# Two residual layers: gated linear recurrence, then sparse attention, then normalisation

A Trainium2 kernel in Tile, and a series of changes to it. Each change is traced through the code, then its result is given.

The kernel streams weight pieces through the `raws` pool, splits each into a high and a low float32r part on ScalarE and VectorE, and `mm3` accumulates three products per block into `main` or `aux` PSUM banks. The first layer builds its recurrence scores in `scores_of` over eight doubling levels, and the second computes compressed, selected and windowed attention in `attend`. Work that follows a finished chunk is written as Python generators in `steps`; `advance` takes one step of each in list order, so it interleaves with the streaming. Tiles of one tag share the slots of their pool: four PSUM banks for `aux`, and one slot per tag in `hg`. Tile derives the semaphores from the accesses to each tile, and a slot passes on only when all accesses to its earlier tile are done.

## The inputs

The reference program's inputs, by name, type and shape:

~~~text
x: float32 [1, 256, 2048]
norm_gains: float32 [2, 2048]
final_gain: float32 [2048]
rel_bias: float32 [32, 16]
hgrn_lb: float32 [3, 2048]
hgrn_w_in: float32 [1, 2048, 8192]
hgrn_head_gain: float32 [1, 128]
hgrn_w_out: float32 [1, 2048, 2048]
nsa_w_in: float32 [1, 2048, 7216]
nsa_pe_k: float32 [1, 32, 128]
nsa_pe_v: float32 [1, 32, 128]
nsa_phi_k_w1: float32 [1, 4096, 128]
nsa_phi_k_b1: float32 [1, 128]
nsa_phi_k_w2: float32 [1, 128, 128]
nsa_phi_v_w1: float32 [1, 4096, 128]
nsa_phi_v_b1: float32 [1, 128]
nsa_phi_v_w2: float32 [1, 128, 128]
nsa_w_out: float32 [1, 2048, 2048]
~~~

## The kernel

This version passes the check below. Parts that the changes do not touch are left out, as marked.

~~~python
from contextlib import ExitStack
import concourse.bass as bass
import concourse.tile as tile
from concourse import mybir
from concourse._compat import with_exitstack
from concourse.masks import make_identity
F32 = mybir.dt.float32
F32R = mybir.dt.float32r
I32 = mybir.dt.int32
U32 = mybir.dt.uint32
AF = mybir.ActivationFunctionType
ALU = mybir.AluOpType
AX = mybir.AxisListType
P = 128
D = 2048
S = 256
KT = D // P
NH = 16
HD = 128
G = 4
EPS = 1e-6
NEG = -1e30
PIECE = 1024
RAW_BUFS = 6
SPLIT_BUFS = 4
LOAD_AHEAD = 8
SPLIT_AHEAD = 4
BIAS_BUFS = 2
SILU_SLOT = (2, 1, 2, 0)
CMP_BLOCK = 32
CMP_STRIDE = 16
NCMP = (S - CMP_BLOCK) // CMP_STRIDE + 1
QSCALE = HD ** -0.5
BUCKETS = 32
T5_LO = [0, 1, 2, 3, 4, 5, 6, 7, 8, 9, 10, 11, 12, 13, 14, 15]
T5_LO += [min(n for n in range(16, 129) if n ** 16 >= 16 ** 16 * 8 ** k) for k in range(16)]
C_Q, C_KC, C_VC, C_KS, C_VS, C_KW, C_VW, C_GATE, C_Z = 0, 2048, 2560, 3072, 3584, 4096, 4608, 5120, 5168
@with_exitstack
def kernel_body(ctx: ExitStack, tc: tile.TileContext, x, norm_gains, final_gain, rel_bias,
# ... lines 40 to 45 left out
    const = ctx.enter_context(tc.tile_pool(name="const", bufs=1))
    dram = ctx.enter_context(tc.tile_pool(name="dram", bufs=1, space=bass.MemoryType.DRAM))
    raws = ctx.enter_context(tc.tile_pool(name="raws", bufs=RAW_BUFS))
    splits = ctx.enter_context(tc.tile_pool(name="splits", bufs=SPLIT_BUFS))
    psm = ctx.enter_context(tc.tile_pool(name="psm", bufs=4, space=bass.MemoryType.PSUM))
    psa = ctx.enter_context(tc.tile_pool(name="psa", bufs=4, space=bass.MemoryType.PSUM))
    ypool = ctx.enter_context(tc.tile_pool(name="ypool", bufs=1))
    ctx.enter_context(tc.manual_schedule())
    def main_bank():
        return psm.tile([P, 512], F32, tag="main", name="mainps")
    def aux_bank():
        return psa.tile([P, 512], F32, tag="aux", name="auxps")
    gn = const.tile([32, P], F32, name="gn")
    nc.scalar.dma_start(gn, norm_gains.rearrange("a (h d) -> (a h) d", d=P))
    ident = const.tile([P, P], F32, name="ident")
    make_identity(nc, ident)
    nc.scalar.activation(ident[:, 0:1], ident[:, 0:1], AF.Identity)
    mhalf = const.tile([P, 8], F32, name="mhalf")
    nc.gpsimd.memset(mhalf, -0.5)
    def rstd_of(dst, ssq, n):
        nc.gpsimd.tensor_scalar(dst, ssq, 1.0 / n, EPS, op0=ALU.mult, op1=ALU.add)
        nc.gpsimd.tensor_tensor(dst, dst, mhalf[:, :dst.shape[-1]], op=ALU.pow)
    def bcast_rows(dst, scaled, rstd):
        yield
        tp = aux_bank()
        for tt in range(2):
            nc.tensor.transpose(tp[:, tt * P:(tt + 1) * P], rstd[:, tt:tt + 1].to_broadcast([P, P]), ident)
        yield
        nc.vector.tensor_copy(dst, tp[:, :S])
        nc.vector.tensor_scalar(scaled, tp[:, :S], QSCALE, None, op0=ALU.mult)
# ... lines 76 to 79 left out
    def per_piece(ncols):
        return max(1, PIECE // ncols)
    def add_own(load, fn, done=None):
        plan.append((dict(load=load, fn=fn, done=done, before=None), None, bool(done)))
    def add_chunk(w, c0, ncols, kind, src, done=None, before=None, late=False, extra=None, cuts=None):
        n = max(1, PIECE // ncols)
        if cuts is None:
            cuts = [list(range(k, min(k + n, KT))) for k in range(0, KT, n)]
        ch = dict(w=w, c0=c0, n=ncols, kind=kind, src=src, done=done, before=before, late=late)
        for i, kts in enumerate(cuts):
            plan.append((ch, kts, i == len(cuts) - 1))
            for more in (extra or {}).get(i, ()):
                more()
    def emit_load(i):
        ch, kts, _ = plan[i]
        raw = raws.tile([P, PIECE], F32, tag="raw", name="raw")
        if ch is None or "load" in ch:
            (kts if ch is None else ch["load"])(raw)
            return raw
        n = ch["n"]
        nc.sync.dma_start(raw[:, :len(kts) * n].rearrange("p (k c) -> p k c", c=n),
                          ch["w"][kts[0] * P:(kts[-1] + 1) * P, ch["c0"]:ch["c0"] + n]
                          .rearrange("(k p) c -> p k c", p=P))
        return raw
    def emit_hi(i):
        ch, kts, _ = plan[i]
        raw = loaded.pop(i)
        if ch is None:
            return None
        m = PIECE if kts is None else len(kts) * ch["n"]
        hi = splits.tile([P, PIECE], F32R, tag="hi", name="hi")
        nc.scalar.copy(hi[:, :m], raw[:, :m])
        return raw, hi
    def emit_lo(i):
        ch, kts, _ = plan[i]
        if ch is None:
            return
        m = PIECE if kts is None else len(kts) * ch["n"]
        raw, hi = parts[i]
        lo = splits.tile([P, PIECE], F32R, tag="lo", name="lo")
        nc.vector.tensor_sub(lo[:, :m], raw[:, :m], hi[:, :m].bitcast(F32))
        if kts is None:
            parts[i] = hi, lo
            return
        parts[i] = [t[:, :m].rearrange("p (k c) -> p k c", c=ch["n"]) for t in (hi, lo)]
    def mm3(dst, ah, al, bh, bl, first, last):
        for n, (a, b) in enumerate(((ah, bh), (ah, bl), (al, bh))):
            nc.tensor.matmul(dst, a, b, start=first and n == 0, stop=last and n == 2, skip_group_check=True)
    def emit_products(i, between=None):
        ch, kts, last = plan[i]
        if kts is None:
            ch["fn"](*parts.pop(i))
            return
        n = ch["n"]
        ah, al = ch["src"]
        if kts[0] == 0:
            if ch["kind"] == "t":
                ch["ps"] = [main_bank() for _ in range(n // 256)]
            elif 2 * n <= 512 and not ch["late"]:
                ps = main_bank()
                ch["ps"] = [ps[:, :n], ps[:, n:2 * n]]
            else:
                ch["ps"] = [main_bank()[:, :n] for _ in range(2)]
            ch["one"] = ch["kind"] == "n" and 2 * n <= 512 and not ch["late"]
            ch["held"] = []
        def feature_major(k, hv, lv):
            for f in range(n // P):
                fs = slice(f * P, (f + 1) * P)
                mm3(ch["ps"][f // 2][:, (f % 2) * S:(f % 2 + 1) * S], hv[:, fs], lv[:, fs],
                    ah[:, k, :], al[:, k, :], k == 0 and f % 2 == 0, k == KT - 1)
        def token_major(k, hv, lv, tts):
            for tt in tts:
                ts = slice(tt * P, (tt + 1) * P)
                mm3(ch["ps"][tt], ah[:, k, ts], al[:, k, ts], hv, lv, k == 0 and (tt == 0 or not ch["one"]),
                    k == KT - 1)
        hv, lv = parts.pop(i)
        if ch["late"] and kts[0] * n >= PIECE:
            ch["held"] += [(k, hv[:, j], lv[:, j]) for j, k in enumerate(kts)]
            if last:
                for tt in range(2):
                    for k, h, l in ch["held"]:
                        token_major(k, h, l, (tt,))
                    ch["late"](tt, ch["ps"][tt])
            return
        for j, k in enumerate(kts):
            if ch["kind"] == "t":
                feature_major(k, hv[:, j], lv[:, j])
            else:
                token_major(k, hv[:, j], lv[:, j], (0, 1))
            if j == 0 and between:
                between()
    def run(gen, delay=0):
        def late():
            for _ in range(2 * delay):
                yield
            yield from gen
        steps.append(late())
    def advance():
        for g in list(steps):
            try:
                next(g)
            except StopIteration:
                steps.remove(g)
    def drain():
        while steps:
            advance()
    def beyond(i, ahead):
        while ahead > 0 and i < len(plan):
            ahead -= plan[i][0] is not None
            i += 1
        return i
    def prefetch(i, ahead):
        n = len(plan)
        while state["hi"] < beyond(i, ahead):
            parts[state["hi"]] = emit_hi(state["hi"])
            state["hi"] += 1
        while state["lo"] < beyond(i, ahead - 1):
            emit_lo(state["lo"])
            state["lo"] += 1
        while state["load"] < min(n, i + LOAD_AHEAD, state["lo"] + RAW_BUFS):
            loaded[state["load"]] = emit_load(state["load"])
            state["load"] += 1
    def start_piece(i):
        while state["hi"] <= min(i, len(plan) - 1):
            j = state["hi"]
            ch, kts, _ = plan[j]
            if ch and ch["before"]:
                ch["before"](kts)
            prefetch(j, 1)
            while state["lo"] <= j:
                emit_lo(state["lo"])
                state["lo"] += 1
            prefetch(j, 0)
    def flush():
        start_piece(2)
        finished = None
        for i, (ch, kts, last) in enumerate(plan):
            starting = ch is not None and ch["before"]
            if ch is not None:
                if finished:
# ... lines 220 to 230 left out
    x1_dram = dram.tile([S, D], F32, name="x1_dram")
    brev_dram = dram.tile([P, NH, 384], F32, name="brev_dram")
    ctxs = {n: ExitStack() for n in ("xg", "start")}
    xgp = ctxs["xg"].enter_context(tc.tile_pool(name="xgp", bufs=1))
    xh = xgp.tile([P, KT, S], F32R, name="xh")
    xl = xgp.tile([P, KT, S], F32R, name="xl")
    yh = ypool.tile([P, KT, S], F32R, name="yh")
    yl = ypool.tile([P, KT, S], F32R, name="yl")
    rstd0 = const.tile([P, 2], F32, name="rstd0")
    rstd1 = const.tile([P, 2], F32, name="rstd1")
    rbc = const.tile([P, S], F32, name="rbc")
    rbcq = const.tile([P, S], F32, name="rbcq")
    pcol = const.tile([P, 2, P], F32, name="pcol")
    gcol = const.tile([P, 32], F32, name="gcol")
    lb = const.tile([P, NH], F32, name="lb")
    oml = const.tile([P, NH], F32, name="oml")
    masks = const.tile([P, 6, 32], U32, name="masks")
    rowmask = const.tile([P, 1], F32, name="rowmask")
# ... lines 249 to 252 left out
    sp = ctxs["start"].enter_context(tc.tile_pool(name="start", bufs=1))
    xt = sp.tile([P, 2, D], F32, name="xt")
    ssqp = sp.tile([P, 2, 4], F32, name="ssqp")
    ssq = sp.tile([P, 2], F32, name="ssq")
    junk = sp.tile([P, 512], F32, name="junk")
    def load_x(c):
        cs = slice(c * 256, (c + 1) * 256)
        nc.sync.dma_start(xt[:, :, cs], x_rows[:, cs].rearrange("(t p) c -> p t c", p=P))
    def split_x(kts):
        if kts[0] % 2:
            return
# ... lines 264 to 276 left out
    def norm_x():
        for _ in range(3):
            yield
        for c in range(4):
            for tt in range(2):
                nc.scalar.activation(junk, xt[:, tt, c * 512:(c + 1) * 512], AF.Square,
                                     accum_out=ssqp[:, tt, c:c + 1])
                yield
                yield
        nc.vector.reduce_sum(ssq, ssqp, axis=AX.X)
        rstd_of(rstd0, ssq, D)
    prow = sp.tile([P, 2, P], F32, name="prow")
    brev = const.tile([NH, 384], F32, name="brev")
    rb = sp.tile([BUCKETS, NH], F32, name="rb")
    def setup():
        si = sp.tile([P, 32], I32, name="si")
        ti = sp.tile([P, 32], I32, name="ti")
        nc.gpsimd.iota(si, pattern=[[0, 32]], base=0, channel_multiplier=1)
        nc.gpsimd.iota(ti, pattern=[[1, 32]], base=0, channel_multiplier=0)
        pidx = sp.tile([P, 1], F32, name="pidx")
        nc.gpsimd.iota(pidx, pattern=[[0, 1]], base=0, channel_multiplier=1, allow_small_or_imprecise_dtypes=True)
        thr = sp.tile([P, 7, 32], F32, name="thr")
        for l in range(7):
            nc.gpsimd.memset(thr[:, l], float(2 ** l // 2))
        bk = sp.tile([BUCKETS, 256], F32, name="bk")
# ... lines 302 to 308 left out
        xi = sp.tile([P, 32], I32, name="xi")
        nc.vector.tensor_tensor(xi, si, ti, op=ALU.bitwise_xor)
        nc.vector.tensor_scalar(rowmask, pidx, float(CMP_BLOCK - 1), None, op0=ALU.is_ge)
        oneh = sp.tile([BUCKETS, 256], F32, name="oneh")
        nc.vector.tensor_scalar(oneh, bk, pidx[:BUCKETS], None, op0=ALU.is_equal)
        gt = sp.tile([P, 32], F32, name="gt")
        nc.vector.tensor_tensor(gt, ti, si, op=ALU.is_ge)
        xf = sp.tile([P, 32], F32, name="xf")
# ... lines 317 to 319 left out
        cg = sp.tile([P, 7, 32], F32, name="cg")
        nc.vector.tensor_tensor(cg, xf[:, None, :].to_broadcast([P, 7, 32]), thr, op=ALU.is_ge)
        nc.vector.tensor_mul(cg, cg, gt[:, None, :].to_broadcast([P, 7, 32]))
        mf = sp.tile([P, 6, 32], F32, name="mf")
# ... lines 324 to 329 left out
        for i in range(2):
            nc.tensor.transpose(pp[:, i * P:(i + 1) * P], prow[:, i, :], ident)
        nc.tensor.matmul(pp[:NH, 256:512], rb, oneh, start=True, stop=True)
        yield
        nc.vector.tensor_copy(pcol.rearrange("p a b -> p (a b)"), pp[:, :2 * P])
# ... lines 335 to 337 left out
        lbm = sp.tile([P, NH], F32, name="lbm")
        lbe = sp.tile([P, 3, NH], F32, name="lbe")
# ... lines 340 to 344 left out
        lbs = sp.tile([P, NH], F32, name="lbs")
# ... lines 346 to 351 left out
    def store_bias():
        for i in range(4):
            hs = slice(4 * i, 4 * i + 4)
            nc.gpsimd.dma_start(brev_dram[:, hs].rearrange("p h j -> h p j"),
                                brev[hs, None, :].to_broadcast([4, P, 384]))
            for _ in range(4):
                yield
    HG = {}
    def f_of(s, ps):
        for a in range(2):
            HG["F", a] = HG["pool"].tile([P, 512], F32, tag=f"Fg{a}", name="Fg")
            HG["K", a] = HG["pool"].tile([P, 512], F32, tag=f"Kg{a}", name="Kg")
            nc.vector.tensor_mul(pair(HG["K", a]), pair(ps[a]), rb2)
        yield
        yield
        for a in range(2):
            nc.scalar.activation(HG["F", a], HG["K", a], AF.Sigmoid)
            nc.scalar.activation(HG["K", a], HG["K", a], AF.Sigmoid, scale=-1.0)
            yield
            yield
        for a in range(2):
            Fg, Kg = HG["F", a], HG["K", a]
            for h in range(2):
                hs = slice(h * S, (h + 1) * S)
                c = 4 * s + 2 * a + h
                nc.vector.tensor_scalar(Fg[:, hs], Fg[:, hs], oml[:, c:c + 1], lb[:, c:c + 1],
                                        op0=ALU.mult, op1=ALU.add)
                nc.vector.tensor_scalar(Kg[:, hs], Kg[:, hs], oml[:, c:c + 1], None, op0=ALU.mult)
            yield
            yield
    def q_done(ps):
        for a in range(2):
            QQ = HG["pool"].tile([P, 2, 512], F32, tag=f"QQ{a}", name="QQ")
            nc.vector.tensor_mul(pair(QQ[:, 0]), pair(ps[a]), rbq2)
            HG["Q", a] = QQ
    def v_done(ps):
        vt = HG["pool"].tile([P, 2, 512], F32, tag="vt", name="vt")
        for tt in range(2):
            nc.scalar.activation(vt[:, tt], ps[tt], AF.Copy, scale=rstd0[:, tt:tt + 1])
        HG["v"] = vt
    def z_done(ps):
        sz = HG["pool"].tile([P, 2, 512], F32, tag="sz", name="sz")
        for tt in range(2):
            nc.scalar.activation(sz[:, tt], ps[tt], AF.Silu, scale=rstd0[:, tt:tt + 1])
        HG["z"] = sz
    def scores_of(a):
        Fg, Kg, QQ = HG["F", a], HG["K", a], HG["Q", a]
        ST, S32 = HG["ST", a], HG["S32", a]
        nc.vector.tensor_mul(QQ[:, 1], QQ[:, 0], Fg)
        TT = HG["pool"].tile([P, 512], F32, tag="TT", name="TT")
        T, off = Fg, 0
        yield
        bank = [aux_bank(), aux_bank(), None]
        lev = [b.rearrange("p (l j t) -> p l j t", l=4, j=4) for b in bank[:2]]
        for l, h in enumerate((1, 2, 4, 8, 16, 32, 64, 128)):
            if h <= 16:
                i0, i1 = (0, 2) if l == 0 else (l + 1, l + 2)
                dst = lev[i0 // 4]
                q0 = 0 if l == 0 else 1
                for j in range(4):
                    for b in range(4):
                        cs = slice(j * P + 32 * b, j * P + 32 * b + 32)
                        nc.tensor.matmul(dst[32 * b:32 * b + 32, i0 % 4:(i1 - 1) % 4 + 1, j, :], Kg[:, cs],
                                         QQ[:, q0:2, cs], start=True, stop=True, tile_position=(0, 32 * b))
            elif h == 32:
                for j in range(4):
                    for b in (0, 2):
                        c = j * P + 32 * b
                        nc.tensor.matmul(lev[1][32 * b:32 * b + 32, 2, j, :], Kg[:, c:c + 32],
                                         QQ[:, 1, c + 32:c + 64], start=True, stop=True, tile_position=(0, 32 * b))
            elif h == 64:
                bank[2] = aux_bank()
                for j in range(4):
                    nc.tensor.matmul(bank[2][0:64, j * 64:j * 64 + 64], Kg[:, j * P:j * P + 64],
                                     QQ[:, 1, j * P + 64:j * P + 128], start=True, stop=True)
            else:
                for hh in range(2):
                    nc.tensor.matmul(bank[2][:, 256 + hh * P:256 + (hh + 1) * P], Kg[:, hh * S:hh * S + P],
                                     QQ[:, 1, hh * S + P:(hh + 1) * S], start=True, stop=True)
            yield
            if h < 128:
                n = 512 // (2 * h)
                Tv = T.rearrange("p (n two) -> p n two", two=2)
                Qv = QQ[:, 1].rearrange("p (n two h) -> p n two h", two=2, h=h)
                Kv = Kg.rearrange("p (n two h) -> p n two h", two=2, h=h)
                nc.vector.tensor_mul(Qv[:, :, 1], Qv[:, :, 1], Tv[:, :, 0:1].to_broadcast([P, n, h]))
                nc.vector.tensor_mul(Kv[:, :, 0], Kv[:, :, 0], Tv[:, :, 1:2].to_broadcast([P, n, h]))
                if h < 64:
                    Tn = TT[:, off:off + n]
                    off += n
                    nc.vector.tensor_mul(Tn, Tv[:, :, 0], Tv[:, :, 1])
                    T = Tn
            if h == 8:
                for i in range(4):
                    nc.vector.copy_predicated(S32, masks[:, i, None, :].to_broadcast([P, 4, 32]), lev[0][:, i])
            elif h == 32:
                for i in range(4, 6):
                    nc.vector.copy_predicated(S32, masks[:, i, None, :].to_broadcast([P, 4, 32]), lev[1][:, i - 4])
                for b in (0, 2):
                    rs = slice(32 * b, 32 * b + 32)
                    nc.scalar.copy(ST[rs, :, 0:3:2, 32 * b + 32:32 * b + 64],
                                   lev[1][rs, 2].rearrange("p (h t) c -> p h t c", h=2))
                for b in range(4):
                    rs = slice(32 * b, 32 * b + 32)
                    nc.gpsimd.tensor_copy(ST[rs, :, 0:3:2, rs], S32[rs].rearrange("p (h t) c -> p h t c", h=2))
            elif h == 128:
                nc.scalar.copy(ST[0:64, :, 0:3:2, 64:128],
                               bank[2][0:64, 0:256].rearrange("p (h t c) -> p h t c", h=2, t=2))
                nc.vector.tensor_copy(ST[:, :, 1, :], bank[2][:, 256:512].rearrange("p (h c) -> p h c", h=2))
            yield
    def mix_of(s, a):
        hg = HG["pool"]
        ST, vt, sz = HG["ST", a], HG["v"], HG["z"]
        yield
        o = aux_bank()
        ov = o.rearrange("p (t h d) -> p t h d", t=2, h=2)
        for hh in range(2):
            vs = [vt[:, tt, (2 * a + hh) * P:(2 * a + hh + 1) * P] for tt in range(2)]
            nc.tensor.matmul(ov[:, 0, hh], ST[:, hh, 0], vs[0], start=True, stop=True)
            nc.tensor.matmul(ov[:, 1, hh], ST[:, hh, 1], vs[0], start=True, stop=False)
            nc.tensor.matmul(ov[:, 1, hh], ST[:, hh, 2], vs[1], start=False, stop=True)
        yield
        oss = hg.tile([P, 4], F32, tag="oss", name="oss")
        rs = hg.tile([P, 4], F32, tag="rs", name="rs")
        y = hg.tile([P, 2, 2, P], F32, tag=f"y{a}", name="y")
        for tt in range(2):
            for hh in range(2):
                nc.scalar.activation(y[:, tt, hh], ov[:, tt, hh], AF.Square,
                                     accum_out=oss[:, 2 * tt + hh:2 * tt + hh + 1])
        rstd_of(rs, oss, HD)
        yield
        yield
        for tt in range(2):
            for hh in range(2):
                nc.vector.scalar_tensor_tensor(y[:, tt, hh], ov[:, tt, hh], rs[:, 2 * tt + hh:2 * tt + hh + 1],
                                               sz[:, tt, (2 * a + hh) * P:(2 * a + hh + 1) * P],
                                               op0=ALU.mult, op1=ALU.mult)
        yield
        yield
        yield
        yt = aux_bank()
        for hh in range(2):
            for tt in range(2):
                nc.tensor.transpose(yt[:, hh * S + tt * P:hh * S + (tt + 1) * P], y[:, tt, hh], ident)
        yield
        us = slice(4 * s + 2 * a, 4 * s + 2 * a + 2)
        dh, dl = (t[:, us].rearrange("p h t -> p (h t)") for t in (yh, yl))
        nc.scalar.activation(dh, yt, AF.Identity, scale=hgain)
        yield
        nc.vector.scalar_tensor_tensor(dl, yt, hgain, dh.bitcast(F32), op0=ALU.mult, op1=ALU.subtract)
    def open_hg():
        drain()
        ctxs.pop("start").close()
        ctxs["hg"] = ExitStack()
        HG["pool"] = ctxs["hg"].enter_context(tc.tile_pool(name="hg", bufs=1))
        for a in range(2):
            HG["ST", a] = HG["pool"].tile([P, 2, 3, P], F32, name=f"ST{a}")
            nc.gpsimd.memset(HG["ST", a], 0.0)
            HG["S32", a] = HG["pool"].tile([P, 4, 32], F32, name=f"S32{a}")
            nc.gpsimd.memset(HG["S32", a], 0.0)
    X = (xh, xl)
    for s in range(4):
        def on_f(ps, s=s):
            if s == 0:
                open_hg()
            if s == 0:
                run(bcast_rows(rbc, rbcq, rstd0))
                run(store_bias(), 8)
            run(f_of(s, ps), 1 if s == 0 else 0)
        def on_q(ps):
            q_done(ps)
            run(scores_of(0))
            run(scores_of(1), 7)
        def on_z(ps, s=s):
            z_done(ps)
            run(mix_of(s, 0))
            run(mix_of(s, 1), 1)
        add_chunk(w_in1, 2048 + 512 * s, 512, "t", X, on_f, before=split_x if s == 0 else None,
                  cuts=[[0], [1]] + [[k, k + 1] for k in range(2, KT, 2)] if s == 0 else None)
        add_chunk(w_in1, 512 * s, 512, "t", X, on_q)
        add_chunk(w_in1, 4096 + 512 * s, 512, "n", X, v_done)
        add_chunk(w_in1, 6144 + 512 * s, 512, "n", X, on_z)
    ssq1 = const.tile([P, 2, 4], F32, name="ssq1")
    ssum = const.tile([P, 2], F32, name="ssum")
    tok = lambda ap, c0, n: ap[:, c0:c0 + n].rearrange("(t p) c -> p t c", p=P)
    res = {}
    def residual(name, ap, c0, n):
        return lambda: plan.append((None, residual_load(name, ap, c0, n), False))
    def residual_load(name, ap, c0, n):
        def load(raw):
            res[name] = raw[:, :2 * n].rearrange("p (t c) -> p t c", t=2)
            nc.sync.dma_start(res[name], tok(ap, c0, n))
        return load
    def x1_of(c, ps):
        x1p, xr = ctxs["x1p"], res["x", c]
        x1 = x1p.tile([P, 2, 512], F32, tag="x1", name="x1")
        sq = x1p.tile([P, 512], F32, tag="sq", name="sq")
# ... lines 549 to 553 left out
        for h in range(2):
            tp = aux_bank()
            tps.append(tp)
            for i in range(2):
                for tt in range(2):
                    c0 = (2 * h + i) * P
                    nc.tensor.transpose(tp[:, i * S + tt * P:i * S + (tt + 1) * P], x1[:, tt, c0:c0 + P], ident)
        yield
        ks = [4 * c + i for i in range(4)]
# ... lines 563 to 580 left out
    def on_x1(c):
        def done(ps):
            if c == 0:
                drain()
                ctxs.pop("hg").close()
                ctxs["x1c"] = ExitStack()
                ctxs["x1p"] = ctxs["x1c"].enter_context(tc.tile_pool(name="x1p", bufs=2))
            run(x1_of(c, ps))
        return done
    for c in range(4):
        add_chunk(w_out1, 512 * c, 512, "n", (yh, yl), on_x1(c),
                  extra={1: [residual(("x", c - 1), x_rows, 512 * (c - 1), 512)]} if c else None)
    NS = {}
    def open_ns():
# ... lines 595 to 598 left out
        NS["p2"] = ctxs["ns"].enter_context(tc.tile_pool(name="ns", bufs=2))
        n1 = ctxs["ns"].enter_context(tc.tile_pool(name="ns1", bufs=1))
        for name, shape in (("K", [P, G, 536]), ("Vs", [P, 2, 512]), ("Vw", [P, 2, 512])):
            NS[name] = [n1.tile(shape, F32R, name=name + part) for part in "hl"]
        NS["gate"] = n1.tile([P, 2, NH, 3], F32, name="gate")
        NS["one"] = n1.tile([P, 1], F32, name="one")
        nc.gpsimd.memset(NS["one"], 1.0)
        scratch = NS["p2"].tile([P, 816], F32, tag="L", name="scratch", bufs=1)
# ... lines 607 to 611 left out
        for name, shape in (("Vc", [P, 512]), ("pc", [P, 2, 2, P])):
            NS[name] = n1.tile(shape, F32R, name=name)
# ... lines 614 to 616 left out
    def kc_done(name, *args):
        def done(ps):
            if name == "kc":
                open_ns()
            kz = [NS["p2"].tile([P, 2, S], F32, tag="zs", name="kz") for _ in range(2)]
            for j in range(2):
                nc.vector.tensor_mul(kz[j], pair(ps[j]), rb2)
            run(compress(name, kz, *args))
        return done
    def compress(name, kz, pe0):
        ns = NS["p2"]
        kh = ns.tile([P, 66 * 16], F32R, tag="ot", name="kh")
        kl = ns.tile([P, 66 * 16], F32R, tag="ot", name="kl")
# ... lines 630 to 640 left out
    def compress_products(name, i):
        def products(wh, wl):
            if i == 0:
                NS[name, "ps"] = aux_bank()
            kh, kl = NS[name]
            wh, wl = (t.rearrange("p (a q c) -> p a q c", a=2, q=4) for t in (wh, wl))
            for q in range(4):
                mm3(NS[name, "ps"][:66, :256], kh[:, :, 4 * i + q], kl[:, :, 4 * i + q], wh[:, :, q, :], wl[:, :, q, :],
                    i == 0 and q == 0, i == 3 and q == 3)
        return products
    def phi(name, b1, finish):
        ab = NS[name, "ps"]
        abs_, hid_all, bia = NS["abs"], NS["hid"], NS["bia"]
# ... lines 654 to 693 left out
    def finish_k(cp, hid):
        n = NCMP + 1
        nc.tensor.matmul(cp[:, :G * n], NS["w2k"], hid.rearrange("p g n -> p (g n)"), start=True, stop=True)
        cp = cp[:, :G * n].rearrange("p (g n) -> p g n", g=G)
        run(split_of([cp, cp[:, :, 0:8]], *([t[:, :, 264:280], t[:, :, 0:8]] for t in NS["K"])))
    def finish_v(cp, hid):
        for g in range(G):
            nc.tensor.matmul(cp[:NCMP, g * P:(g + 1) * P], hid[:, g, :NCMP], NS["w2v"], start=True, stop=True)
        v, cp = NS["Vc"], cp[:NCMP]
        nc.scalar.copy(v[0:NCMP], cp)
        nc.scalar.copy(v[32:32 + NCMP], cp)
        nc.vector.tensor_sub(v[64:64 + NCMP], cp, v[0:NCMP].bitcast(F32))
    def k_done(off):
        def done(ps):
            ks = [NS["p2"].tile([P, 2, S], F32, tag="zs", name="ks") for _ in range(2)]
            for j in range(2):
                nc.vector.tensor_mul(ks[j], pair(ps[j]), rb2)
            run(split_of(ks, *([t[:, 2 * j:2 * j + 2, off:off + 256] for j in range(2)] for t in NS["K"])))
        return done
    def vs_done(ps):
        run(split_of(ps, *([t[:, tt] for tt in range(2)] for t in NS["Vs"]),
                     [rstd1[:, tt:tt + 1] for tt in range(2)]))
    def vw_done(j):
        n = 280 if j == 0 else 232
        def done(ps):
            gate = NS["gate"]
            run(split_of([p[:, :n] for p in ps], *([t[:, tt, 280 * j:280 * j + n] for tt in range(2)] for t in NS["Vw"]),
                         [rstd1[:, tt:tt + 1] for tt in range(2)]))
            if j == 1:
                for tt in range(2):
                    nc.scalar.activation(gate[:, tt].rearrange("p h c -> p (h c)"), ps[tt][:, 232:280], AF.Sigmoid,
                                         scale=rstd1[:, tt:tt + 1])
                NS["bias"] = {}
                for a in range(2):
                    get_bias(0, a)
                nc.vector.tensor_scalar(gate[:, 0, :, 0], gate[:, 0, :, 0], rowmask, None, op0=ALU.mult)
        return done
    def q_done1(g):
        def done(ps):
            qs = [NS["p2"].tile([P, 2, S], F32, tag="zs", name="qs") for _ in range(2)]
            for a in range(2):
                nc.vector.tensor_mul(qs[a], pair(ps[a]), rbq2)
                run(q_split(g, a, qs[a]), 1 + 2 * a)
            if g == 0:
                for n in range(G):
                    run(attend(n), 12 * n + 2)
        return done
    def q_split(g, a, q):
        NS["q", g, a] = [NS["p2"].tile([P, 2, S], F32R, tag="q" + part, name="q" + part, bufs=3) for part in "hl"]
        yield from split_of([q], *([t] for t in NS["q", g, a]))
    def get_bias(g, a):
        b = NS["p2"].tile([P, 2, S], F32, tag="bias", name="bias", bufs=BIAS_BUFS)
        src = brev_dram[:, 4 * g + 2 * a:4 * g + 2 * a + 2, :]
        nc.gpsimd.dma_start(b, bass.AP(tensor=src.tensor, offset=src.offset + HD - 1,
                                       ap=[[NH * 384 - 1, P], [384, 2], [1, S]]))
        NS["bias"][a] = b
    def attend(g):
# ... lines 751 to 754 left out
        def logits(h):
            b0, b1, b2 = aux_bank(), aux_bank(), aux_bank()
            ks = [t[:, g] for t in NS["K"]]
            first = [bass.AP(tensor=k.tensor, offset=k.offset, ap=[list(k.ap[0]), [280, 2], [1, 136]]) for k in ks]
            for tt, dst, (kh, kl) in ((0, b0[:, 0:272], first), (1, b1[:, 0:272], [k[:, 8:280] for k in ks]),
                                      (1, b2[:, 0:256], [k[:, 280:536] for k in ks])):
                qh, ql = (t[:, h % 2, tt * P:(tt + 1) * P] for t in NS["q", g, h // 2])
                mm3(dst, qh, ql, kh, kl, True, True)
            l = ns.tile([P, 816], F32, tag="L", name="L", bufs=1)
            mx = ns.tile([P, 6], F32, tag="mx", name="mx")
            sm = ns.tile([P, 6], F32, tag="sm", name="sm")
            bi = bias[h // 2][:, h % 2]
            nc.gpsimd.memset(l[:, 263:288], 0.0)
            prt = ((1, b0[:, 8:136], bi[:, 128:256], l[:, 0:128]),
                   (0, b0[:, 0:7], bi[:, 159:256:16], l[:, 256:263]),
                   (2, b0[:, 136:264], bi[:, 128:256], l[:, 128:256]),
                   (4, b1[:, 0:256], bi, l[:, 304:560]),
                   (3, b1[:, 256:271], bi[:, 31:256:16], l[:, 288:303]),
                   (5, b2[:, 0:256], bi, l[:, 560:816]))
            L[h] = l, sm, prt, mx
        def biased(h):
            l, sm, prt, mx = L[h]
            for i, lg, b, dst in prt:
                nc.vector.tensor_tensor_reduce(out=dst, in0=lg, in1=b, op0=ALU.add, op1=ALU.max, scale=1.0,
                                               scalar=-3e38, accum_out=mx[:, i:i + 1])
            nc.vector.tensor_scalar(mx, mx, -1.0, None, op0=ALU.mult)
        def exps(h):
            l, sm, prt, mx = L[h]
            for i, lg, b, dst in prt:
                nc.scalar.activation(dst, dst, AF.Exp, bias=mx[:, i:i + 1], accum_out=sm[:, i:i + 1])
        def weigh(h):
            l, sm, prt, _ = L[h]
            sm3 = sm.rearrange("p (t c) -> p t c", t=2)
            nc.vector.reciprocal(sm, sm)
            nc.vector.tensor_mul(sm3, sm3, gate[:, :, 4 * g + h, :])
            for i, lg, b, dst in prt:
                if i in (4, 5):
                    nc.scalar.activation(dst, dst, AF.Copy, scale=sm[:, i:i + 1])
                else:
                    nc.vector.tensor_scalar(dst, dst, sm[:, i:i + 1], None, op0=ALU.mult)
        def transposes(h):
            l, _, _, _ = L.pop(h)
            a, hh = h // 2, h % 2
            if hh == 0:
                pT[a] = [ns.tile([P, 6, 2, P], F32R, tag="p" + part, name="p" + part, bufs=1) for part in "hl"]
            t1, t2 = aux_bank(), aux_bank()
            for i, c0 in enumerate((0, 128, 304, 432)):
                nc.tensor.transpose(t1[:, i * P:(i + 1) * P], l[:, c0:c0 + P], ident)
            for i, c0 in enumerate((560, 688)):
                nc.tensor.transpose(t2[:, i * P:(i + 1) * P], l[:, c0:c0 + P], ident)
            nc.tensor.transpose(t2[:47, 256:384], l[:, 256:303], ident)
            L["t", h] = t1, t2
        def evacuate(h):
            t1, t2 = L.pop(("t", h))
            a, hh = h // 2, h % 2
            ph, pl = pT[a]
            srcs = ((t1.rearrange("p (a t) -> p a t", a=4), slice(0, 4)),
                    (t2[:, 0:256].rearrange("p (a t) -> p a t", a=2), slice(4, 6)))
            pc = NS["pc"][:, hh]
            for t, ks in srcs:
                nc.scalar.copy(ph[:, ks, hh, :], t)
            for tt in range(2):
                nc.scalar.copy(pc[64:64 + NCMP, tt], t2[32 * tt:32 * tt + NCMP, 256:384])
            for t, ks in srcs:
                nc.vector.tensor_sub(pl[:, ks, hh, :], t, ph[:, ks, hh, :].bitcast(F32))
            nc.vector.tensor_copy(pc[0:NCMP], pc[64:64 + NCMP].bitcast(F32))
            for tt in range(2):
                nc.vector.tensor_sub(pc[32:32 + NCMP, tt], t2[32 * tt:32 * tt + NCMP, 256:384],
                                     pc[64:64 + NCMP, tt].bitcast(F32))
        def values(a, half):
            if half == 0:
                pT["o"] = aux_bank()
                if a == 0:
                    ot = ns.tile([P, 66 * 16], F32, tag="ot", name="ot")
# ... lines 829 to 834 left out
            for n, (v, st, i) in enumerate(blocks):
                mm3(dst, *(t[:, st, gs] for t in v), *(t[:, i].rearrange("p h t -> p (h t)") for t in pT[a]),
                    half == 0 and n == 0, False)
            nc.tensor.matmul(dst, Vc[:79, gs], NS["pc"][:79, :, half], start=False, stop=True, skip_group_check=True)
        def values_out(a):
            o = pT["o"]
            nc.scalar.copy(pT["ot"][:, 2 * a:2 * a + 2], o.rearrange("p (t h c) -> p h t c", t=2, h=2))
        turns = {}
        def at(slot, after, f, *a):
            turns.setdefault(2 * slot + after, []).append((f, a))
# ... lines 845 to 862 left out
    def z_done1(g):
        def done(ps):
            run(gated(g, ps, NS.pop(("o", g))))
        return done
    def gated(g, ps, ov):
        ks = [slice(4 * g + 2 * a, 4 * g + 2 * a + 2) for a in range(2)]
        zs = [NS["p2"].tile([P, 2, S], F32, tag="zs", name="zs") for _ in range(2)]
# ... lines 870 to 888 left out
        for a in range(2):
            nc.vector.tensor_sub(yl[:, ks[a]], zs[a], yh[:, ks[a]].bitcast(F32))
    def w1_piece(name, w1, i, b1, finish):
        wv = w1[0].rearrange("(a q d) c -> d a q c", a=2, d=P)
        def load(raw):
            rv = raw.rearrange("p (a q c) -> p a q c", a=2, q=4)
            for a in range(2):
                nc.sync.dma_start(rv[:, a], wv[:, a, 4 * i:4 * i + 4])
        def done(_):
            run(phi(name, b1, finish))
        return lambda: add_own(load, compress_products(name, i), done if i == 3 else None)
# ... lines 900 to 915 left out
    FN = {}
    def open_fin():
        drain()
        ctxs.pop("ns").close()
        ctxs.pop("xg").close()
        ctxs["fin"] = ExitStack()
        fin = ctxs["fin"].enter_context(tc.tile_pool(name="fin", bufs=1))
        for name, shape in (("x2", [P, 2, D]), ("fg", [P, D]), ("ssq", [P, 2, 4]), ("ss", [P, 2]), ("ms", [P, 2, 3]),
                            ("sq", [P, 512])):
            FN[name] = fin.tile(shape, F32, name="fin_" + name)
        nc.gpsimd.dma_start(FN["fg"], bass.AP(tensor=final_gain.tensor, offset=final_gain.offset,
                                              ap=[[0, P], [1, D]]))
    def x2_of(c, c0, n, ps):
        x2 = FN["x2"][:, :, c0:c0 + n]
        for tt in range(2):
            nc.vector.tensor_add(x2[:, tt], ps[tt], res["x1", c][:, tt])
        yield
        for tt in range(2):
            nc.scalar.activation(FN["sq"][:, :n], x2[:, tt], AF.Square, accum_out=FN["ssq"][:, tt, c:c + 1])
        yield
        for tt in range(2):
            nc.vector.tensor_mul(x2[:, tt], x2[:, tt], FN["fg"][:, c0:c0 + n])
        if c == 3:
            mean_so_far()
    def x2_done(c, c0, n):
        def done(ps):
            if c == 0:
                open_fin()
            run(x2_of(c, c0, n, ps))
        return done
# ... lines 946 to 959 left out
    def mean_so_far():
        for tt in range(2):
            nc.vector.reduce_sum(FN["ss"][:, tt:tt + 1], FN["ssq"][:, tt], axis=AX.X)
            nc.vector.tensor_scalar(FN["ms"][:, tt, 0:1], FN["ss"][:, tt:tt + 1], 1.0 / D, EPS, op0=ALU.mult, op1=ALU.add)
# ... lines 964 to 994 left out
_INS = ['x', 'norm_gains', 'final_gain', 'rel_bias', 'hgrn_lb', 'hgrn_w_in', 'hgrn_head_gain', 'hgrn_w_out',
        'nsa_w_in', 'nsa_pe_k', 'nsa_pe_v', 'nsa_phi_k_w1', 'nsa_phi_k_b1', 'nsa_phi_k_w2',
        'nsa_phi_v_w1', 'nsa_phi_v_b1', 'nsa_phi_v_w2', 'nsa_w_out']
_OUTS = [((1, 256, 2048), 'float32')]
def kernel(**inputs):
# ... lines 1000 to 1006 left out
    for name in _INS:
        a = _np.ascontiguousarray(inputs[name])
        arrays[f"in_{name}_dram"] = a
        args.append(nc.dram_tensor(f"in_{name}_dram", a.shape, _mybir.dt.from_np(a.dtype), kind="ExternalInput").ap())
    for i, (shape, dtype) in enumerate(_OUTS):
        dt = _mybir.dt.from_np(_np.dtype(dtype))
        args.append(nc.dram_tensor(f"out_{i}_dram", shape, dt, kind="ExternalOutput").ap())
# ... lines 1014 to 1019 left out
~~~

## The check

Each version is built for the chip and then run in the instruction-level simulator with its race detector on. The run must end, and the outputs must be finite and agree with the reference within bounds. A version can fail by a data race (a PSUM bank conflict among them), a semaphore race, a deadlock, NaN or inf, wrong values, a read of memory that it has not written, or a refusal by the build. The simulator fills memory that was never written with NaN and refuses most reads of bytes that still belong to an earlier tile. Tile gives a tile its slot at its first write; tiles of one tag take their slots in the order in which the code first writes them, while other ready work may be reordered; a deadlock over slots is found when the kernel is built.

## Change 1, to the kernel above

~~~diff
--- before.py
+++ after.py
@@ -398,14 +398,15 @@
         Fg, Kg, QQ = HG["F", a], HG["K", a], HG["Q", a]
         ST, S32 = HG["ST", a], HG["S32", a]
         nc.vector.tensor_mul(QQ[:, 1], QQ[:, 0], Fg)
-        TT = HG["pool"].tile([P, 512], F32, tag="TT", name="TT")
+        TT = HG["pool"].tile([P, 512], F32, tag=f"TT{a}", name="TT")
         T, off = Fg, 0
         yield
-        bank = [aux_bank(), aux_bank(), None]
-        lev = [b.rearrange("p (l j t) -> p l j t", l=4, j=4) for b in bank[:2]]
+        lev = []
         for l, h in enumerate((1, 2, 4, 8, 16, 32, 64, 128)):
             if h <= 16:
                 i0, i1 = (0, 2) if l == 0 else (l + 1, l + 2)
+                if h in (1, 8):
+                    lev.append(aux_bank().rearrange("p (l j t) -> p l j t", l=4, j=4))
                 dst = lev[i0 // 4]
                 q0 = 0 if l == 0 else 1
                 for j in range(4):
@@ -420,13 +421,13 @@
                         nc.tensor.matmul(lev[1][32 * b:32 * b + 32, 2, j, :], Kg[:, c:c + 32],
                                          QQ[:, 1, c + 32:c + 64], start=True, stop=True, tile_position=(0, 32 * b))
             elif h == 64:
-                bank[2] = aux_bank()
+                far = aux_bank()
                 for j in range(4):
-                    nc.tensor.matmul(bank[2][0:64, j * 64:j * 64 + 64], Kg[:, j * P:j * P + 64],
+                    nc.tensor.matmul(far[0:64, j * 64:j * 64 + 64], Kg[:, j * P:j * P + 64],
                                      QQ[:, 1, j * P + 64:j * P + 128], start=True, stop=True)
             else:
                 for hh in range(2):
-                    nc.tensor.matmul(bank[2][:, 256 + hh * P:256 + (hh + 1) * P], Kg[:, hh * S:hh * S + P],
+                    nc.tensor.matmul(far[:, 256 + hh * P:256 + (hh + 1) * P], Kg[:, hh * S:hh * S + P],
                                      QQ[:, 1, hh * S + P:(hh + 1) * S], start=True, stop=True)
             yield
             if h < 128:
@@ -441,7 +442,7 @@
                     off += n
                     nc.vector.tensor_mul(Tn, Tv[:, :, 0], Tv[:, :, 1])
                     T = Tn
-            if h == 8:
+            if h == 4:
                 for i in range(4):
                     nc.vector.copy_predicated(S32, masks[:, i, None, :].to_broadcast([P, 4, 32]), lev[0][:, i])
             elif h == 32:
@@ -456,8 +457,8 @@
                     nc.gpsimd.tensor_copy(ST[rs, :, 0:3:2, rs], S32[rs].rearrange("p (h t) c -> p h t c", h=2))
             elif h == 128:
                 nc.scalar.copy(ST[0:64, :, 0:3:2, 64:128],
-                               bank[2][0:64, 0:256].rearrange("p (h t c) -> p h t c", h=2, t=2))
-                nc.vector.tensor_copy(ST[:, :, 1, :], bank[2][:, 256:512].rearrange("p (h c) -> p h c", h=2))
+                               far[0:64, 0:256].rearrange("p (h t c) -> p h t c", h=2, t=2))
+                nc.vector.tensor_copy(ST[:, :, 1, :], far[:, 256:512].rearrange("p (h c) -> p h c", h=2))
             yield
     def mix_of(s, a):
         hg = HG["pool"]
@@ -521,7 +522,7 @@
         def on_q(ps):
             q_done(ps)
             run(scores_of(0))
-            run(scores_of(1), 7)
+            run(scores_of(1))
         def on_z(ps, s=s):
             z_done(ps)
             run(mix_of(s, 0))
~~~

In `scores_of`, each `a` gets its own `TT` tag, aux banks are taken as levels reach them, `lev[0]` is merged into `S32` at `h == 4`, and `scores_of(1)` starts without its delay. Two things are to be checked: whether every slice of `lev[0]` is written before its `copy_predicated` reads it, and whether the four `psa` slots serve both interleaved generators in first-write order.

The index `i0` is 0 at `h` 1 and `l + 1` afterwards. The matmuls therefore write slices 0 and 1 at `h` 1, slice 2 at `h` 2 and slice 3 at `h` 4. Each slice is covered by four `j` and four `b`: 128 partitions and 128 columns. All 512 columns of `lev[0]` are written by matmuls emitted before the `h == 4` merge, and `h` 8 starts on slice 0 of `lev[1]`.

`advance` steps the two generators in turn, so aux banks are first written in this order: both `lev[0]` at `h` 1, both `lev[1]` at `h` 8, both `far` at `h` 64. The first four fill the four slots. The two `far` banks reuse the `lev[0]` slots, whose last readers are the `copy_predicated` calls at `h == 4`; these need no level after 4 of either generator.

The tag `f"TT{a}"` gives each generator its own slot, so the `Tn` write of `scores_of(1)` at `h` 1 waits for no access of `scores_of(0)`. Every wait points back to earlier work.

Verdict: it passes the check.

Result: the version passed the check.

## Change 2, on top of change 1

~~~diff
--- before.py
+++ after.py
@@ -398,7 +398,7 @@
         Fg, Kg, QQ = HG["F", a], HG["K", a], HG["Q", a]
         ST, S32 = HG["ST", a], HG["S32", a]
         nc.vector.tensor_mul(QQ[:, 1], QQ[:, 0], Fg)
-        TT = HG["pool"].tile([P, 512], F32, tag=f"TT{a}", name="TT")
+        TT = HG["pool"].tile([P, 512], F32, tag="TT", name="TT")
         T, off = Fg, 0
         yield
         lev = []
~~~

The change gives the `TT` tiles of `scores_of(0)` and `scores_of(1)` one common tag in the `hg` pool instead of one tag per `a`. Two things are to be checked: whether each generator's accesses to `TT` can all finish before the other's first write takes the slot, and whether each level's `T` still holds its own generator's products when `Tv` is read.

The pool `hg` has `bufs=1`, so the tag `TT` has one slot. `on_q` starts both generators without a delay, and each round of `advance` steps `scores_of(0)`, then `scores_of(1)`. At `h` 1 the first takes the slot by writing `Tn`; the second reaches its own first write in the same round. The first tile is last read as `Tv` at `h` 64.

That read belongs to multiplies which overwrite `QQ[:, 1]` and `Kg` columns read by the `h` 64 matmuls into `far`, so the matmuls come first. `far` is an aux tile, and the code first writes the `lev[1]` bank of `scores_of(1)`, at `h` 8, before it. Those `h` 8 matmuls read operands scaled at `h` 2 from the second `TT`. That tile waits for the slot, so each step waits for the next and none can start.

Within a tile, `n` runs 256, 128, 64, 32, 16, 8 at a growing `off`: 504 of 512 columns, with no overlap. The slot does not pass on before the last read, so the products stay intact; what never ends is the wait for the slot.

Verdict: it deadlocks.

Result: the version deadlocked.

~~~text
DeadlockException: Deadlock detected!
Tile raw_991 (needed by I-992, InstDMACopy from kernel.py::100) is waiting for a slot of tag 'raw' (without tag= or offset=, a tile's tag is its name) of pool 'raws' (bufs=6); all of that tag's slots are held by raw_741, raw_775, raw_805, raw_835, raw_874, raw_934.
Tile TT_869 (needed by I-929, InstTensorTensor from kernel.py::443) is waiting for a slot of tag 'TT' (without tag= or offset=, a tile's tag is its name) of pool 'hg' (bufs=1); all of that tag's slots are held by TT_867.
Tile hi_1110 (needed by I-1111, InstTensorCopy from kernel.py::111) is waiting for a slot of tag 'hi' (without tag= or offset=, a tile's tag is its name) of pool 'splits' (bufs=4); all of that tag's slots are held by hi_1051, hi_870, hi_930, hi_987.
[cut]
~~~

## Change 3, to the kernel above

~~~diff
--- before.py
+++ after.py
@@ -765,12 +765,12 @@
             sm = ns.tile([P, 6], F32, tag="sm", name="sm")
             bi = bias[h // 2][:, h % 2]
             nc.gpsimd.memset(l[:, 263:288], 0.0)
-            prt = ((1, b0[:, 8:136], bi[:, 128:256], l[:, 0:128]),
-                   (0, b0[:, 0:7], bi[:, 159:256:16], l[:, 256:263]),
-                   (2, b0[:, 136:264], bi[:, 128:256], l[:, 128:256]),
-                   (4, b1[:, 0:256], bi, l[:, 304:560]),
-                   (3, b1[:, 256:271], bi[:, 31:256:16], l[:, 288:303]),
-                   (5, b2[:, 0:256], bi, l[:, 560:816]))
+            prt = ((1, b1[:, 0:128], bi[:, 128:256], l[:, 0:128]),
+                   (0, b2[:, 272:279], bi[:, 159:256:16], l[:, 256:263]),
+                   (2, b1[:, 128:256], bi[:, 128:256], l[:, 128:256]),
+                   (4, b2[:, 0:256], bi, l[:, 304:560]),
+                   (3, b2[:, 256:271], bi[:, 31:256:16], l[:, 288:303]),
+                   (5, b1[:, 256:512], bi, l[:, 560:816]))
             L[h] = l, sm, prt, mx
         def biased(h):
             l, sm, prt, mx = L[h]
~~~

In `logits`, the six `prt` entries now take their logits from new column ranges of `b1` and `b2`, and none from `b0`, while biases and destinations in `l` stay. Two things are to be checked: whether the `mm3` calls write every column of `b1` and `b2` that `prt` names, and whether each range holds the query tile and keys that its bias and destination expect.

The `mm3` calls write `b0[:, 0:272]`, `b1[:, 0:272]` and `b2[:, 0:256]`, and nothing else in `logits` writes these banks. `biased` walks `prt` in order and reads each range as `in0=lg`. Entry 1 reads `b1[:, 0:128]`, which is written. Entry 0 comes next and reads `b2[:, 272:279]`, which starts 17 columns past the last written column of `b2`.

The slot under `b2` is one of four that earlier aux tiles used; `yt` in `mix_of`, for one, fills all 512 columns of its bank. Columns 272 to 278 were not rewritten for `b2`, so they still belong to an earlier tile, and the simulator refuses the read. Entry 3 at `b2[:, 256:271]` and entry 5 at `b1[:, 256:512]`, of which only 16 columns are written, have the same fault later in `prt`.

The second place fails too. `b1` holds the `tt` 1 queries, while entries 1 and 2 carry the `tt` 0 bias `bi[:, 128:256]`, and entry 4 takes the keys from 280 on in place of those from 8 on. That would give wrong values, but the read of entry 0 stops the run first.

Verdict: it reads memory that it has not written, or goes out of bounds.

Result: the version read memory that it had not written, or went out of bounds.

~~~text
RuntimeError: Attempt to read data for psum tensor auxps_7566 (id: 127) accessed memory that's potentially conflicting with
  - auxps_5385 (line 57, id: 97)
~~~
